# A change to a kernel

A Trainium2 kernel in Tile. Each change is traced through the code before it is run; then its result is given, and at the end why.

## The inputs

From the reference program:

~~~python
D_MODEL = 1024
BATCH = 1
SEQ = 2048
DEPTH = 1
GRID_W = 64
F32 = jnp.float32
EPS = 1e-6
HY_WIDTH = D_MODEL // 4
NA_HEAD_DIM = 64
NA_WIDTH = D_MODEL // 2
NA_HEADS = NA_WIDTH // NA_HEAD_DIM
POOL_WIDTH = D_MODEL // 4
POOL_WINDOWS = (2, 4, 8, 16)
POOL_GROUPS = len(POOL_WINDOWS)
POOL_GROUP_DIM = POOL_WIDTH // POOL_GROUPS
IN_WIDTH = 3 * HY_WIDTH + 3 * NA_WIDTH + POOL_WIDTH
SHORT_CONV = 3
FILTER_EMB = 33
FILTER_BANDS = (FILTER_EMB - 1) // 2
FILTER_HIDDEN = 64
DECAY_FAST = 0.3
DECAY_SLOW = 1.5
DECAY_TARGET = 1e-2
NA_KH_MAX = 8
NA_KW = 16
N_EXPERTS = 16
EC_CAPACITY = 2
EXPERT_FF = 2 * D_MODEL
kernel_name = 'hybrid_hyena_natten_pool_ecmoe_encoder'
_drawn_inputs = setup_inputs
def setup_inputs(seed: int = 0) -> dict:
    key = jax.random.key(seed)
    ks = jax.random.split(key, 24)
    n = lambda k, s, sc: jax.random.normal(k, s, F32) * sc
    gain = lambda k, s: 1.0 + 0.02 * jax.random.normal(k, s, F32)
    L_ = DEPTH
    return {
        'x': jax.random.normal(ks[0], (BATCH, SEQ, D_MODEL), F32),
        'norm1_g': gain(ks[1], (L_, D_MODEL)),
        'w_in': n(ks[2], (L_, D_MODEL, IN_WIDTH), D_MODEL ** -0.5),
        'hy_short_w': n(ks[3], (L_, SHORT_CONV, 3 * HY_WIDTH), SHORT_CONV ** -0.5),
        'hy_short_b': n(ks[4], (L_, 3 * HY_WIDTH), 0.02),
        'hy_f_w1': n(ks[5], (L_, FILTER_EMB, FILTER_HIDDEN), FILTER_EMB ** -0.5),
        'hy_f_b1': n(ks[6], (L_, FILTER_HIDDEN), 0.02),
        'hy_f_w2': n(ks[7], (L_, FILTER_HIDDEN, FILTER_HIDDEN), FILTER_HIDDEN ** -0.5),
        'hy_f_b2': n(ks[8], (L_, FILTER_HIDDEN), 0.02),
        'hy_f_wout': n(ks[9], (L_, FILTER_HIDDEN, 2 * HY_WIDTH), FILTER_HIDDEN ** -0.5),
        'hy_f_freq': gain(ks[10], (L_, FILTER_HIDDEN)),
        'hy_skip': n(ks[11], (L_, HY_WIDTH), 1.0),
        'na_rpb': n(ks[12], (L_, NA_HEADS, 2 * NA_KH_MAX - 1, 2 * NA_KW - 1), 0.02),
        'pool_w': n(ks[13], (L_, POOL_GROUPS, POOL_GROUP_DIM, POOL_GROUP_DIM), POOL_GROUP_DIM ** -0.5),
        'pool_scale': 1.0 + 0.1 * jax.random.normal(ks[14], (L_, POOL_WIDTH), F32),
        'mix_norm_g': gain(ks[15], (L_, D_MODEL)),
        'w_out': n(ks[16], (L_, D_MODEL, D_MODEL), D_MODEL ** -0.5),
        'norm2_g': gain(ks[17], (L_, D_MODEL)),
        'w_router': n(ks[18], (L_, D_MODEL, N_EXPERTS), D_MODEL ** -0.5),
        'w_gate': n(ks[19], (L_, N_EXPERTS, D_MODEL, EXPERT_FF), D_MODEL ** -0.5),
        'w_up': n(ks[20], (L_, N_EXPERTS, D_MODEL, EXPERT_FF), D_MODEL ** -0.5),
        'w_down': n(ks[21], (L_, N_EXPERTS, EXPERT_FF, D_MODEL), EXPERT_FF ** -0.5),
        'final_g': gain(ks[22], (D_MODEL,)),
    }
def setup_inputs(seed=0):
    import zlib
    import numpy as np
    out = dict(_drawn_inputs(seed))
    spreads = {}
    factors = {'hy_short_b': 3.504,
     'hy_f_b1': 3.81,
     'hy_f_b2': 3.735,
     'hy_f_freq': 4.953,
     'na_rpb': 4.748,
     'mix_norm_g': 3.292,
     'norm2_g': 4.972,
     'final_g': 2.827}
    for name, (base, spread) in spreads.items():
        noise = np.random.default_rng([zlib.crc32(name.encode()), seed]).standard_normal(out[name].shape)
        drawn = base * np.exp(spread * noise) if base else spread * noise
        out[name] = __import__('jax').numpy.asarray(drawn.astype(out[name].dtype))
    for name, factor in factors.items():
        out[name] = (out[name] * factor).astype(out[name].dtype)
    return out
~~~

## The kernel

This version passes the check below. Parts that the changes do not touch are left out, as marked.

~~~python
import contextlib
import itertools
import math
import numpy as np
import concourse.bass as bass
import concourse.tile as tile
from concourse import mybir
F = mybir.dt.float32
R = mybir.dt.float32r
BF = mybir.dt.bfloat16
I32 = mybir.dt.int32
U32 = mybir.dt.uint32
AF = mybir.ActivationFunctionType
OP = mybir.AluOpType
AX = mybir.AxisListType
PSUM = bass.MemoryType.PSUM
DRAM = bass.MemoryType.DRAM
L = 2048
D = 1024
EPS = 1e-6
NE = 16
CAP = 256
FF = 2048
BIG = 1.0e30
DIGITS = (4, 4, 4, 3)
MAGIC = 12582912.0
TWO_PI_BELOW = 6.283185
F1, F2, H1, HZ, HY = 0,0,0,0,0
def _parts(m):
    m = np.ascontiguousarray(m).astype(np.float32)
    h = ((m.view(np.uint32) + np.uint32(0x800)) & np.uint32(0xFFFFF000)).view(np.float32)
    return h, m - h
def _consts():
    c = {}
    c["ident"] = np.eye(128, dtype=np.float32)
    n1 = np.arange(128)
    n2 = np.arange(16)
    n = 16 * n1[:, None] + n2[None, :]
    j = np.arange(64)
    fwd = np.zeros((128, 16, 2, 64, 2))
    inv = np.zeros((64, 2, 16, 2, 128))
    for a in range(2):
        k1 = 2 * j + a
        th = 2.0 * np.pi * ((n[:, :, None] * k1[None, None, :]) % 4096) / 4096.0
        fwd[:, :, a, :, 0] = np.cos(th)
        fwd[:, :, a, :, 1] = -np.sin(th)
        tt = np.transpose(th, (2, 1, 0))
        inv[:, 0, :, a, :] = np.cos(tt) * (2.0 / 4096.0)
        inv[:, 1, :, a, :] = -np.sin(tt) * (2.0 / 4096.0)
    alt = 1.0 - 2.0 * (n1 % 2)
    fwd[:, :, 0, 0, 1] = alt[:, None]
    inv[0, 1, :, 0, :] = alt[None, :] * (2.0 / 4096.0)
    c["dft_f"] = np.stack(_parts(fwd.reshape(128, 16, 2, 128)), axis=2)
    c["dft_g"] = np.ascontiguousarray(fwd.reshape(128, 16, 2, 128)).astype(np.float32)
    c["dft_i"] = np.ascontiguousarray(inv.reshape(128, 16, 2, 128)).astype(np.float32)
    k2 = np.arange(16)
    ph = 2.0 * np.pi * ((n2[:, None] * k2[None, :]) % 16) / 16.0
    cs, sn = np.cos(ph), np.sin(ph)
    ph32 = 2.0 * np.pi * ((n2[:, None] * (1 + 2 * k2[None, :])) % 32) / 32.0
    c32, s32 = np.cos(ph32), np.sin(ph32)
    z = np.zeros((4, 2, 16, 2, 4, 16))
    iv = np.zeros((2, 4, 16, 4, 2, 16))
    for s in range(4):
        z[s, 0, :, 0, s, :] = cs
        z[s, 1, :, 0, s, :] = sn
        z[s, 0, :, 1, s, :] = -sn
        z[s, 1, :, 1, s, :] = cs
        iv[0, s, :, s, 0, :] = cs.T
        iv[1, s, :, s, 0, :] = -sn.T
        iv[0, s, :, s, 1, :] = sn.T
        iv[1, s, :, s, 1, :] = cs.T
    z0, iv0 = z.copy(), iv.copy()
    z0[0] = 0.0
# ... lines 74 to 108 left out
    edge = np.zeros((128, 2, 16), f32)
    for g, w in enumerate((2, 4, 8, 16)):
        rows = slice((g % 2) * 64, (g % 2) * 64 + 64)
        wr[rows, g // 2] = 1.0 / w
        for q in range(16):
            tt = q if q < 8 else L - 16 + q
            cnt = min(L, tt + w // 2) - max(0, tt - w // 2)
            edge[rows, g // 2, q] = f32(1.0) / f32(cnt)
    c["pool_e"] = np.concatenate([wr, edge.reshape(128, 32)], axis=1)
    p = np.arange(128)
    c["same_e"] = (p[:, None] % 16 == p[None, :] % 16).astype(f32)
    c["prev_e"] = ((p[:, None] % 16 == p[None, :] % 16) & (p[:, None] // 16 < p[None, :] // 16)).astype(f32)
    jt = np.array([[q * 4.0 ** (n - 1 - k) * 2.0 ** (-9 * ph) for q in range(4)]
                   for ph, n in enumerate(DIGITS) for k in range(n)], f32)
    c["search"] = np.tile(jt.reshape(1, -1), (128, 1))
    c["iota"] = np.tile(np.arange(256, dtype=f32)[None], (128, 1))
# ... lines 125 to 129 left out
def _layouts(a):
    f = np.zeros((128, 451), np.float32)
    f[0:33, 0:64] = a["hy_f_w1"][0]
    for h in range(2):
        r = slice(h * 64, h * 64 + 64)
        f[r, 64 + h * 64:128 + h * 64] = a["hy_f_w2"][0]
        f[r, 192:448] = a["hy_f_wout"][0][:, h * 256:h * 256 + 256]
        for q, n in enumerate(("hy_f_b1", "hy_f_b2", "hy_f_freq")):
            f[r, 448 + q] = a[n][0]
    g = np.zeros((128, 258), np.float32)
# ... lines 140 to 148 left out
    return {"par_f": f, "par_p": g, "par_h": h, "rpb_r": np.ascontiguousarray(rpb).reshape(120, 31)}
def _bc(ap, n, rows=128):
    return bass.AP(tensor=ap.tensor, offset=ap.offset, ap=[[0, rows], [1, n]])
class Trunk:
    def __init__(self, tc, i, o, c):
        self.tc, self.nc, self.i, self.o, self.c = tc, tc.nc, i, o, c
        self.n = 0
    def name(self, s):
        self.n += 1
        return f"{s}_{self.n}"
    def sb(self, pool, shape, tag, dt=F, bufs=None):
        kw = {} if bufs is None else {"bufs": bufs}
        return pool.tile(list(shape), dt, tag=tag, name=self.name(tag), **kw)
    def bank(self, tag, shape=(128, 512)):
        pool, bufs = self.psb[tag]
        return pool.tile(list(shape), F, tag=tag, name=self.name(tag), bufs=bufs)
    def rms(self, pool, ss, n, w):
        a = self.sb(pool, [128, w], f"rms_a{w}", bufs=2)
        self.nc.gpsimd.tensor_scalar(a, ss, 1.0 / n, EPS, op0=OP.mult, op1=OP.add)
        r = self.sb(pool, [128, w], f"rms_r{w}", bufs=2)
        self.nc.gpsimd.tensor_tensor(r, a, self.mhalf[:, 0:w], op=OP.pow)
        self.mark = self.nc.cur_bb.bb.instructions[-1]
        return r
    def split(self, hi, lo, src):
        self.nc.scalar.activation(hi, src, AF.Copy)
        self.nc.vector.tensor_tensor(lo, src, hi.bitcast(F), op=OP.subtract)
    def mm3(self, out, lh, ll, rh, rl, start, stop):
        mm = self.nc.tensor.matmul
        mm(out, lhsT=lh, rhs=rh, start=start, stop=False)
        mm(out, lhsT=lh, rhs=rl, start=False, stop=False)
        mm(out, lhsT=ll, rhs=rh, start=False, stop=stop)
    def prep(self, pool, early, chunk, out):
        nc = self.nc
        x = self.i["x"].rearrange("b s d -> (b s) d")
        th = self.sb(pool, [128, 8, 512], "hT_h", R, bufs=2)
        tl = self.sb(pool, [128, 8, 512], "hT_l", R, bufs=2)
        out[chunk] = th, tl
        for t in range(4):
            xt = self.sb(early, [128, D], "x0", bufs=4)
            nc.sync.dma_start(xt, x[(chunk * 4 + t) * 128:(chunk * 4 + t + 1) * 128])
            if chunk + t == 0:
                nc.sync.dma_start(self.g1, _bc(self.i["norm1_g"], D))
            sq = self.sb(pool, [128, D], "e2", BF, bufs=4)
            ss = self.sb(pool, [128, 1], "ss1", bufs=3)
            nc.scalar.activation(sq, xt, AF.Square, accum_out=ss)
            rs = self.rms(pool, ss, D, 1)
            nc.vector.scalar_tensor_tensor(xt, xt, rs, self.g1, op0=OP.mult, op1=OP.mult)
            for q in range(2):
                pt = self.bank("tp")
                for d in range(4):
                    dd = q * 4 + d
                    nc.tensor.transpose(pt[:, d * 128:(d + 1) * 128], xt[:, dd * 128:(dd + 1) * 128], self.ident)
                pv = pt.rearrange("p (d t) -> p d t", d=4)
                self.split(th[:, q * 4:q * 4 + 4, t * 128:(t + 1) * 128],
                           tl[:, q * 4:q * 4 + 4, t * 128:(t + 1) * 128], pv)
            yield
    def proj(self, pool, early):
        nc, i = self.nc, self.i
        w_in = i["w_in"][0].rearrange("(c p) n -> p c n", p=128)
        self.g1 = self.sb(early, [128, D], "g1", bufs=1)
        ht = {}
        for _ in self.prep(pool, early, 0, ht):
            pass
        groups = ((1, 2), (0, 9), (7, 8), (5, 6), (3, 4))
        for half, group in itertools.product(range(2), groups):
            if 3 in group:
                rows = slice(half * 16, half * 16 + 16)
                for k, (c0, k0, nk) in enumerate(self.CB):
                    nc.gpsimd.dma_start(self.Vc[k][rows], self.Vd.rearrange("(r c) n -> r c n", c=64)[rows, k0:k0 + nk])
            w = {}
            for s in group:
                wh, wl = [], []
                for q in range(2):
                    raw = self.sb(pool, [128, 4, 256], "w1_r", bufs=2)
                    nc.sync.dma_start(raw, w_in[:, q * 4:q * 4 + 4, s * 256:(s + 1) * 256])
                    h = self.sb(pool, [128, 4, 256], "w1_h", R, bufs=4)
                    l = self.sb(pool, [128, 4, 256], "w1_l", R, bufs=4)
                    self.split(h, l, raw)
                    wh += [h[:, d] for d in range(4)]
                    wl += [l[:, d] for d in range(4)]
                w[s] = wh, wl
            for ch in range(2):
                chunk = half * 2 + ch
                ahead = None
                if group == groups[-1] and chunk == 1 or group == groups[0] and ch == 0:
                    ahead = self.prep(pool, early, chunk + 1, ht)
                for s, m in itertools.product(group, range(2)):
                    if ahead:
                        next(ahead)
                    self.slab(pool, s, m, chunk, *w[s], *ht[chunk])
                    yield half, s
    def slab(self, pool, s, m, chunk, wh, wl, hh, hl):
        nc = self.nc
        pt = self.bank("mm")
        if s in (7, 8):
            for t2 in range(2):
                sl = slice((m * 2 + t2) * 128, (m * 2 + t2 + 1) * 128)
                for d in range(8):
                    self.mm3(pt[:, t2 * 256:(t2 + 1) * 256], hh[:, d, sl], hl[:, d, sl],
                             wh[d], wl[d], d == 0, d == 7)
            ev = self.sb(pool, [128, 2, 256], "e2", bufs=4)
            nc.scalar.activation(ev, pt.rearrange("p (a b) -> p a b", a=2), AF.Copy)
            t0 = (chunk * 4 + m * 2) * 128
            dst = self.Vd[t0:t0 + 256, (s - 7) * 256:(s - 6) * 256]
            nc.scalar.dma_start(dst.rearrange("(a p) n -> p a n", p=128), ev)
            return
        for d in range(8):
            self.mm3(pt, wh[d][:, m * 128:(m + 1) * 128], wl[d][:, m * 128:(m + 1) * 128],
                     hh[:, d, :], hl[:, d, :], d == 0, d == 7)
        tok = slice(chunk * 512, chunk * 512 + 512)
        if s in (3, 4):
            qh = self.sb(pool, [128, 4, 8, 16], "e2", R, bufs=4)
            ql = self.sb(pool, [128, 4, 8, 16], "e2", R, bufs=4)
            pv = pt.rearrange("p (r b c) -> p b r c", r=8, b=4)
            nc.scalar.activation(qh[:, 0:2], pv[:, 0:4:3], AF.Copy, scale=-0.125)
            nc.scalar.activation(qh[:, 2:4], pv[:, 1:3], AF.Copy, scale=-0.125)
            for k, b in enumerate(self.QB):
                nc.vector.scalar_tensor_tensor(ql[:, k], pv[:, b], -0.125, qh[:, k].bitcast(F),
                                               op0=OP.mult, op1=OP.subtract)
            r0 = (s - 3) * 256 + m * 128
            for eng, dst, src in ((nc.scalar, self.QHd, qh), (nc.gpsimd, self.QLd, ql)):
                eng.dma_start(dst[r0:r0 + 128, tok].bitcast(F), src.rearrange("p b r c -> p (b r c)").bitcast(F))
        elif s in (5, 6):
            kh = self.sb(pool, [128, 512], "e2", R, bufs=4)
            kl = self.sb(pool, [128, 512], "e2", R, bufs=4)
            self.split(kh, kl, pt)
            r0 = (s - 5) * 256 + m * 128
            nc.scalar.dma_start(self.KHd[r0:r0 + 128, tok].bitcast(F), kh.bitcast(F))
            nc.gpsimd.dma_start(self.KLd[r0:r0 + 128, tok].bitcast(F), kl.bitcast(F))
        else:
            ev = self.sb(pool, [128, 512], "e2", bufs=4)
            nc.scalar.activation(ev, pt, AF.Copy)
            r0 = (s if s < 3 else 3) * 256 + m * 128
            nc.scalar.dma_start(self.Ud[r0:r0 + 128, tok], ev)
    def filt(self, pool):
        nc, i, c = self.nc, self.i, self.c
        sb = lambda shape, tag, dt=F, bufs=1: self.sb(pool, shape, tag, dt, bufs)
# ... lines 286 to 288 left out
        nc.gpsimd.dma_start(pf, c["par_f"])
        if HZ + HY + F2 < 3:
            nc.gpsimd.dma_start(self.d3, c["dft_3"])
        if HZ + HY + F2 > 0:
            nc.gpsimd.dma_start(self.d2.bitcast(F), c["dft_2"])
        w1, w2, wo = pf[0:33, 0:64], pf[:, 64:192], pf[:, 192:448]
# ... lines 295 to 297 left out
        def sine(out, src, b):
            u, k, r = t2(), t2(), t2()
            nc.vector.tensor_scalar(u, src, par[:, b:b + 1], par[:, 3:4], op0=OP.add, op1=OP.mult)
            nc.vector.tensor_scalar(k, u, MAGIC, None, op0=OP.add)
            nc.vector.scalar_tensor_tensor(r, k, MAGIC, u, op0=OP.subtract, op1=OP.subtract, reverse1=True)
            nc.scalar.activation(out, r, AF.Sin, scale=TWO_PI_BELOW)
# ... lines 304 to 317 left out
        for q in range(8):
            n0 = 2 * q
            dec = t4([128, 2, 2, 256])
            nc.gpsimd.dma_start(dec, c["decay"][:, n0:n0 + 2])
            if F1:
                fm = sb([128, 2, 2, 2, 128], "f_dft", R, 2)
                nc.gpsimd.dma_start(fm.bitcast(F), c["dft_f"][:, n0:n0 + 2])
# ... lines 325 to 336 left out
            for a in range(2):
                eo, eh = t2((128, 2, 256), R), t2((128, 2, 256), R) if F1 else None
                nc.gpsimd.tensor_tensor(eo.bitcast(F), fb[0], fb[1], op=OP.subtract if a else OP.add)
                if F1:
                    self.split(eh, eo, eo.bitcast(F))
                pa = self.bank("tp", (128, 2, 256))
                for e in range(2):
                    if F1:
                        self.mm3(pa[:, e, :], fm[:, e, 0, a, :], fm[:, e, 1, a, :], eh[:, e, :], eo[:, e, :], True, True)
                    else:
# ... lines 347 to 349 left out
        for g4 in range(8):
            at, ah = t4([128, 4, 256], R), t4([128, 4, 256], R) if F2 else None
            nc.gpsimd.dma_start(at.bitcast(F), self.Fd[g4 * 4:g4 * 4 + 4].rearrange("g p n -> p g n"))
            if F2:
                self.split(ah, at, at.bitcast(F))
            ht = t4([128, 4, 256])
            for g2 in range(2):
                ph = self.bank("fl", (128, 2, 256))
                for e in range(2):
                    k, x = g2 * 2 + e, 0 if g4 + g2 + e else 2
                    if F2:
                        self.mm3(ph[:, e, :], self.d2[:, 0, x], self.d2[:, 1, x], ah[:, k, :], at[:, k, :], True, True)
                    else:
# ... lines 363 to 366 left out
    def to_groups(self, ev, dst, a, n0, pa):
        self.nc.scalar.activation(ev, pa, AF.Copy)
        v = dst.rearrange("(a g) (r n) c -> a (g r) n c", a=2, n=16)
        self.nc.scalar.dma_start(v[a, :, n0:n0 + 2, :], ev)
    def hyena(self, pool):
# ... lines 372 to 379 left out
        N = 1024
        def conv(t, y, part):
            u = t4([128, N + 2])
            a = part * N
            lo, hi = max(a - 1, 0), min(a + N + 1, L)
            if part == 0:
                nc.gpsimd.memset(u[:, 0:1], 0.0)
            else:
                nc.gpsimd.memset(u[:, N + 1:N + 2], 0.0)
            nc.gpsimd.dma_start(u[:, lo - a + 1:hi - a + 1], self.Ud[t * 128:(t + 1) * 128, lo:hi])
            nc.scalar.activation(y, u[:, 1:N + 1], AF.Identity, scale=sw[:, t, 1:2], bias=sbias[:, t:t + 1])
            nc.vector.scalar_tensor_tensor(y, u[:, 0:N], sw[:, t, 0:1], y, op0=OP.mult, op1=OP.add)
            nc.vector.scalar_tensor_tensor(y, u[:, 2:N + 2], sw[:, t, 2:3], y, op0=OP.mult, op1=OP.add)
# ... lines 393 to 402 left out
        for q in range(8):
            n0 = 2 * q
            if H1:
                fm = sb([128, 2, 2, 2, 128], "f_dft", R, 2)
                nc.gpsimd.dma_start(fm.bitcast(F), c["dft_f"][:, n0:n0 + 2])
# ... lines 408 to 411 left out
            for e in range(2):
                for h in range(2):
                    nc.tensor.transpose(pt[:, e, h, :], zs[h].rearrange("p (a b) -> p b a", b=16)[:, n0 + e, :], self.ident)
            if H1:
                zh, zl = t2(R), t2(R)
                self.split(zh, zl, pt.rearrange("p e h c -> p e (h c)"))
# ... lines 418 to 420 left out
            for a in range(2):
                pa = self.bank("tp", (128, 2, 256))
                for e in range(2):
                    if H1:
                        self.mm3(pa[:, e, :], fm[:, e, 0, a, :], fm[:, e, 1, a, :], zh[:, e, :], zl[:, e, :], True, True)
                    else:
# ... lines 427 to 429 left out
        for g4 in range(8):
            gr = slice(g4 * 4, g4 * 4 + 4)
            at, ah = t4([128, 4, 256], R), t4([128, 4, 256], R) if HZ else None
            nc.gpsimd.dma_start(at.bitcast(F), self.Zd[gr].rearrange("g p n -> p g n"))
            if HZ:
                self.split(ah, at, at.bitcast(F))
            h1 = t4([128, 4, 256])
# ... lines 437 to 451 left out
            for g2 in range(2):
                gs = slice(g2 * 2, g2 * 2 + 2)
                first = [g4 * 4 + g2 * 2 + e == 0 for e in range(2)]
                pz = self.bank("fl", (128, 2, 256))
                for e in range(2):
                    k, x = g2 * 2 + e, 2 if first[e] else 0
                    if HZ:
                        self.mm3(pz[:, e, :], self.d2[:, 0, x], self.d2[:, 1, x], ah[:, k, :], at[:, k, :], True, True)
                    else:
                        nc.tensor.matmul(pz[:, e, :], lhsT=self.d3[:, x], rhs=at[:, k, :].bitcast(F), start=True, stop=True)
                y, y1, yh = t2(R), t2(), t2(R) if HY else None
                yf = y.bitcast(F)
                nc.vector.tensor_tensor(yf, pz, h1[:, gs], op=OP.mult)
                for q in range(2):
                    i0, o0 = slice(q * 64, q * 64 + 64), slice(64 - q * 64, 128 - q * 64)
                    nc.vector.tensor_tensor(y1[o0], pz[i0], h2[i0, gs], op=OP.mult)
                nc.vector.scalar_tensor_tensor(yf, y1, self.sign, yf, op0=OP.mult, op1=OP.add)
                if HY:
                    self.split(yh, y, yf)
                pb = self.bank("tp", (128, 2, 256))
                for e in range(2):
                    x = 3 if first[e] else 1
                    if HY:
                        self.mm3(pb[:, e, :], self.d2[:, 0, x], self.d2[:, 1, x], yh[:, e, :], y[:, e, :], True, True)
                    else:
# ... lines 477 to 509 left out
    def pooling(self, pool):
# ... lines 511 to 521 left out
        N = 512
        W = N + 16
# ... lines 524 to 557 left out
    QB = (0, 3, 1, 2)
    CB = ((0, 0, 24), (16, 8, 32), (32, 24, 32), (48, 40, 24))
    RB = ((0, 0, 11), (8, 4, 15), (16, 12, 15), (24, 20, 12))
    def bias_tables(self, pool):
# ... lines 562 to 568 left out
        cols = (((0, 9, 8, 0, 0, 1), (9, 7, 7, -1, 8, 0)), ((0, 16, 16, -1, 8, 0),), ((0, 9, 8, -1, 8, 0), (9, 7, 0, 0, 9, 1)))
        for k, cb in enumerate((0, 1, 3)):
            nk = self.CB[cb][2]
            nc.sync.dma_start(self.Cd[k].rearrange("q (x r) c -> (q x) (r c)", x=8), big[:, 0:15 * nk])
            yield
            for h in range(2):
                dst = self.Ce[k].rearrange("v q (x r) -> (v q x) r", x=4)[h * 512:h * 512 + 512]
                nc.sync.dma_start(dst.rearrange("(p x) r -> p x r", x=4),
                                  big[:, None, 0:22 * nk].to_broadcast([128, 4, 22 * nk]))
                yield
        for k, cb in enumerate((0, 1, 3)):
            nk = self.CB[cb][2]
            dst, src = self.Cd[k], self.Nd
            for q0, n, w, ws, d, ds in cols[k]:
                nc.sync.dma_start(
                    bass.AP(tensor=dst.tensor, offset=dst.offset + q0 * 120 * nk + w, ap=[[120 * nk + ws, n], [nk, 120], [1, 16]]),
                    bass.AP(tensor=src.tensor, offset=src.offset + d, ap=[[ds, n], [31, 120], [1, 16]]))
            yield
        for k, cb in enumerate((0, 1, 3)):
            nk = self.CB[cb][2]
            src = self.Cd[k]
            nc.sync.dma_start(self.Ce[k][:, :, 28 * nk:60 * nk],
                              bass.AP(tensor=src.tensor, offset=src.offset, ap=[[4 * nk, 8], [60 * nk, 32], [1, 32 * nk]]))
            yield
    def load_bias(self, tb, hg, rb, cb):
        k = (0, 1, 1, 2)[cb]
        row = 4 * self.CB[cb][2]
        src = self.Ce[k]
        parts = (((0, 4, 0, 1, 4, 0, 0, 11), (4, 4, 4, 0, 4, 1, 0, 15)), ((0, 4, 4, 0, 0, 1, 0, 15),), (),
                 ((5, 3, 5, 1, 7, 0, 3, 12),))[rb]
        for q0, n, v, vs, a, as_, d, nr in parts:
            self.nc.sync.dma_start(
                tb[q0 * 16:(q0 + n) * 16, d * row:(d + nr) * row],
                bass.AP(tensor=src.tensor, offset=src.offset + (v * 32 + hg) * 22 * row + a * row,
                        ap=[[vs * 32 * 22 * row + as_ * row, n], [44 * row, 16], [1, nr * row]]))
    def attention(self, kpool, get_pool):
# ... lines 605 to 613 left out
        def chunks_of(rb, wide):
            nkr, nkc = self.RB[rb][2], 32 if wide else 24
            rc = 5 if nkr == 15 and not wide else 4
            chunks = [(x, min(rc, nkr - x)) for x in range(0, nkr, rc)]
            full = sum(n == rc for x, n in chunks)
            parts = [(0, full, rc * nkc)]
            if full < len(chunks):
                parts.append((full, len(chunks), chunks[-1][1] * nkc))
            return chunks, parts
        def load(u):
            hg, rb, g = units[u]
            _, k0, nkr = self.RB[rb]
            src = lambda d, a, b: d[hg * 256:hg * 256 + 256].rearrange("(h p) t -> p h t", p=64)[:, :, a:b].bitcast(F)
            k = None
            if g == 0:
                k = kb([128, 4, 960], "at_k", R, 2)
                have = 0
                if rb:
                    _, p0, pn = self.RB[rb - 1]
                    have = (p0 + pn - k0) * 64
                    nc.gpsimd.tensor_copy(k[:, :, 0:have], keys[0][:, :, (k0 - p0) * 64:pn * 64])
                keys[0] = k
                for half, d in ((0, self.KHd), (1, self.KLd)):
                    nc.sync.dma_start(k[half * 64:half * 64 + 64, :, have:nkr * 64].bitcast(F),
                                      src(d, k0 * 64 + have, (k0 + nkr) * 64))
            q1 = kb([128, 4, 256], "at_q1", R, 2)
            q2 = low[u % 2]
# ... lines 641 to 643 left out
            for cb in (1,) if g else (0, 3):
                if rb == 0:
                    bias[cb] = kb([128, 60 * self.CB[cb][2]], f"at_t{cb}")
                self.load_bias(bias[cb], hg, rb, cb)
            return k, q1, q2
        def load_values(u):
            hg, rb, g = units[u]
            k0 = self.RB[rb][1]
            chunks, parts = chunks_of(rb, g)
            vs = []
            for cb in self.QB[g * 2:g * 2 + 2]:
                nkc = self.CB[cb][2]
                src = self.Vc[cb].rearrange("r c n -> (r c) n")[:, hg * 256:hg * 256 + 256]
                values = lambda t0, n, p: src[t0:t0 + n * p].rearrange("(i p) n -> p i n", p=p)
                if g:
                    if rb == 0:
                        wide[cb] = sb([128, 8, 256], f"at_vw{cb}")
                        nc.sync.dma_start(wide[cb], values(0, 8, 128))
                    v = wide[cb][:, k0 // 4:min(k0 // 4 + 4, 8)]
                else:
                    v = sb([128, 3, 256], "at_v", F, 2)
                    for ca, cz, rows in parts:
                        nc.sync.dma_start(v[0:rows, ca:cz, :], values((k0 + chunks[ca][0]) * nkc, cz - ca, rows))
                vs.append(v)
            return vs
# ... lines 669 to 672 left out
        mark = nc.cur_bb.bb.instructions[-1]
        for u, (hg, rb, g) in enumerate(units):
            (k, q1, q2), vs = ahead
            if g == 0:
# ... lines 677 to 683 left out
            else:
                tabs = bias
            _, k0, nkr = self.RB[rb]
            nkc = 32 if g else 24
            nk = nkr * nkc
            first = 12 * nkc if rb == 3 else 0
            chunks, parts = chunks_of(rb, g)
            for j, cb in enumerate(self.QB[g * 2:g * 2 + 2]):
                c0, kc0, _ = self.CB[cb]
                v = vs[j]
                mins = sb([128, 4], "at_min", F, 2)
                po = self.bank("o", (128, 2, 128))
                qs = slice(j * 128, j * 128 + 128)
                for h in range(4):
                    ps = self.bank("s")
                    kv = kst[:, h, 0:nkr * 64].rearrange("p (r c) -> p r c", c=64)[:, :, kc0:kc0 + nkc]
                    out = ps[:, 0:nk]
                    nc.tensor.matmul(out, lhsT=q1[:, h, qs], rhs=kv, start=True, stop=False)
                    nc.tensor.matmul(out, lhsT=q2[:, h, qs], rhs=kv, start=False, stop=True)
                    s = sb([128, 480], "at_s", F, 5)
                    grid = lambda x: x.rearrange("p (r c) -> p r c", c=nkc)
                    tv = tabs[min(cb, 1) if g else cb][:, first:first + 4 * nk].rearrange("p (r h c) -> p r h c", h=4, c=nkc)[:, ::-1, h, ::-1]
                    nc.vector.tensor_tensor_reduce(out=grid(s[:, 0:nk]), in0=grid(out), in1=tv, scale=1.0, scalar=3.0e38,
                                                   op0=OP.add, op1=OP.min, accum_out=mins[:, h:h + 1])
# ... lines 708 to 715 left out
                    for (ca, cz, rows) in parts:
                        if step % 2 == 0:
                            nc.vector.tensor_copy(p[0:rows, ca:cz], pt[0:rows, ca:cz])
                        else:
                            nc.scalar.activation(p[0:rows, ca:cz], pt[0:rows, ca:cz], AF.Copy)
                    step += 1
                    if h % 2 == 0:
                        even = p
                    else:
                        for ci, (x, n) in enumerate(chunks):
                            for hh, pp in ((h - 1, even), (h, p)):
                                nc.tensor.matmul(po[hh % 2 * 64:hh % 2 * 64 + 64, h // 2, :],
                                                 lhsT=v[0:n * nkc, ci, hh * 64:hh * 64 + 64], rhs=pp[0:n * nkc, ci, :],
                                                 start=ci == 0, stop=ci == len(chunks) - 1)
                    if h == 3:
                        nc.scalar.activation(o[:, :, :, c0:c0 + 16], po.rearrange("p a (r c) -> p a r c", r=8), AF.Copy)
                        if g and j:
                            dst = self.Yad[hg * 256:hg * 256 + 256, rb * 512:rb * 512 + 512]
                            last = u + 1 == len(units)
# ... lines 735 to 743 left out
                            eng = nc.sync if last else nc.gpsimd
                            for q, b in enumerate(self.QB):
                                eng.dma_start(dst[:, :, self.CB[b][0]:self.CB[b][0] + 16],
                                                    rt[q * 4:q * 4 + 4].rearrange("p (r c) -> p r c", r=8))
                    yield
    def load_wo(self, pool):
# ... lines 750 to 758 left out
        for c in range(17):
# ... lines 760 to 764 left out
            for k in range(c * 2, c * 2 + 2):
                if k < 32:
                    d, ns = k // 4, slice(k % 4 * 256, k % 4 * 256 + 256)
                    raw = sb([128, 256], "wo_raw", F, 2)
                    nc.gpsimd.dma_start(raw, wsrc[:, d, ns])
                    queue.append((raw, d, ns))
            yield
    def mix(self, pool, chunk, bufs=1):
# ... lines 773 to 775 left out
        ml = sb([128, 8, 256], "mx_l", R)
        tok = slice(chunk * 256, chunk * 256 + 256)
        pss = self.bank("s")
        for gi, (src, c, n) in enumerate(self.mixers):
            total = None
            for k in range(0, n, 2):
# ... lines 782 to 784 left out
                if n == 4:
                    for half in range(2):
                        nc.sync.dma_start(sq[half * 64:half * 64 + 64],
                                          bass.AP(tensor=self.Rd.tensor, offset=self.Rd.offset + (k * 2 + half) * L + chunk * 256,
                                                  ap=[[0, 64], [2 * L, 2], [1, 256]]))
                    nc.vector.tensor_tensor(y, y, sq, op=OP.mult)
                self.split(mh[:, c + k:c + k + 2], ml[:, c + k:c + k + 2], y)
                nc.scalar.activation(sq, y, AF.Square)
                if total is not None:
                    nc.vector.tensor_tensor(sq, sq, total, op=OP.add)
                total = sq
# ... lines 796 to 799 left out
        ss = sb([128, 6], "mx_ss", F, 2)
        for gi, (src, c, n) in enumerate(self.mixers):
            nc.scalar.activation(ss[:, gi * 2:gi * 2 + 2], pss[:, gi * 2:gi * 2 + 2], AF.Copy, scale=1.0 / (n * 128))
        return mh, ml, self.rms(pool, ss, 1, 6)
    def out_proj(self, pool, ready):
# ... lines 805 to 818 left out
        def route(chunk, tiles, xh, xl, rs):
            nt, cols = len(tiles), slice(tiles[0] * 128, (tiles[-1] + 1) * 128)
            pr = self.bank("o")
            if chunk * 2 + tiles[0] < 15:
# ... lines 823 to 842 left out
            nc.vector.tensor_reduce(mx[:, 0, 0:nt], e[:, 0:nt], axis=AX.X, op=OP.max)
            for k, t in enumerate(tiles):
                nc.vector.tensor_scalar(e[:, k], e[:, k], mx[:, 0, k:k + 1], rs[t], op0=OP.subtract, op1=OP.mult)
                nc.scalar.activation(e[:, k], e[:, k], AF.Exp, accum_out=mx[:, 1, k:k + 1])
            nc.vector.reciprocal(mx[:, 2, 0:nt], mx[:, 1, 0:nt])
            for k, t in enumerate(tiles):
                nc.vector.tensor_scalar(aff[:, t, chunk, :], e[:, k], mx[:, 2, k:k + 1], None, op0=OP.mult)
        for chunk in range(8):
# ... lines 851 to 856 left out
            for t in range(2):
                ti = chunk * 2 + t
                rows = slice(ti * 128, ti * 128 + 128)
                ts = slice(t * 128, t * 128 + 128)
                xt = sb([128, D], "wo_x", F, 3)
                nc.sync.dma_start(xt, x[rows])
                for n in range(2):
                    ns = slice(n * 512, n * 512 + 512)
                    for gi, (src, c, k) in enumerate(self.mixers):
                        pt = self.bank("mm")
                        for d in range(c, c + k):
# ... lines 868 to 874 left out
                    self.split(xh[:, n * 4:n * 4 + 4, ts], xl[:, n * 4:n * 4 + 4, ts], pt)
                nc.gpsimd.dma_start(self.Acc[rows], xt)
                hr = sb([128, D], "wo_hr", F, 2)
                ss = sb([128, 1], "wo_ss", F, 2)
# ... lines 879 to 884 left out
                nc.vector.scalar_tensor_tensor(hr, xt, rs[t], g2, op0=OP.mult, op1=OP.mult)
                nc.sync.dma_start(self.Hr[rows, 0:D], hr)
            dst = self.Hr[chunk * 256:chunk * 256 + 256, D:D + NE]
            nc.sync.dma_start(dst.rearrange("(h p) e -> p h e", p=128), aff[:, :, chunk, :])
# ... lines 889 to 891 left out
    def top_tokens(self, pool):
# ... lines 893 to 897 left out
        def digits(ph):
            raw = sb([128, 256], "tk_raw", I32, 1)
            low = 30 - 2 * sum(DIGITS[:ph + 1])
            nc.vector.tensor_scalar(raw, aff, low, (1 << 2 * DIGITS[ph]) - 1, op0=OP.logical_shift_right, op1=OP.bitwise_and)
            yield
            d = sb([128, 256], "tk_d", BF, 2)
            nc.vector.tensor_scalar(d, raw, 2.0 ** (-9 * ph), None, op0=OP.mult)
            part.append(d)
            yield
# ... lines 907 to 909 left out
        r = 0
        for ph, n in enumerate(DIGITS):
            if ph == 0:
                v = part[0]
# ... lines 914 to 954 left out
        part = []
        for k, m in enumerate((gt, eq)):
            run = sb([128, 256], f"tk_run{k}")
            nc.vector.tensor_tensor_scan(run, m, zero, off[:, k:k + 1], op0=OP.add, op1=OP.add)
# ... lines 959 to 966 left out
    def experts(self, pool):
# ... lines 968 to 983 left out
        def weights(src):
            raw = sb(list(src.shape), "mo_raw", F, 3)
            nc.sync.dma_start(raw, src)
            h = sb(list(src.shape), "mo_wh", R, 3)
            l = sb(list(src.shape), "mo_wl", R, 3)
            self.split(h, l, raw)
            return h, l
# ... lines 991 to 1014 left out
        def lookahead(e):
# ... lines 1016 to 1019 left out
            for h in range(2):
                for q in range(2):
                    pt = self.bank("tp", (128, 4, 128))
                    for d in range(4):
                        dd = q * 4 + d
                        nc.tensor.transpose(pt[:, d, :], xg[h][:, dd * 128:(dd + 1) * 128], self.ident)
                    sl = (slice(None), slice(q * 4, q * 4 + 4), slice(h * 128, h * 128 + 128))
                    self.split(xh[sl], xl[sl], pt)
                    self.first = nc.cur_bb.bb.instructions[-1]
# ... lines 1029 to 1034 left out
        for e in range(NE):
# ... lines 1036 to 1038 left out
            for f in range(8):
                if e == 0 and f == 1:
                    late.close()
                    late.enter_context(self.tc.issue_after(first))
                if e == 1 and f == 0:
                    late.close()
                acc = []
                for src in (wg, wu):
                    w, wlo = weights(src[e, :, :, f * 256:f * 256 + 256])
                    pt = self.bank("mm", (128, 2, 256))
                    for m in range(2):
                        ms = slice(m * 128, m * 128 + 128)
                        for d in range(8):
                            self.mm3(pt[:, m, :], w[:, d, ms], wlo[:, d, ms], xh[:, d, :], xl[:, d, :], d == 0, d == 7)
# ... lines 1053 to 1056 left out
                self.split(hh[:, f * 2:f * 2 + 2], hl[:, f * 2:f * 2 + 2], s)
                if f == 3 and e + 1 < NE:
                    nxt = lookahead(e + 1)
            po = [[self.bank("mm") for n in range(2)] for h in range(2)]
            for u in range(8):
                w, wlo = weights(wd[e, :, u * 2:u * 2 + 2, :])
                for h in range(2):
                    for n in range(2):
                        for d in range(2):
                            dd = u * 2 + d
                            ts = slice(h * 128, h * 128 + 128)
                            ns = slice(n * 512, n * 512 + 512)
                            self.mm3(po[h][n], hh[:, dd, ts], hl[:, dd, ts], w[:, d, ns], wlo[:, d, ns], dd == 0, dd == 15)
            last = e == NE - 1
            if last:
                self.final_all(pool, gf, out)
            for h in range(2):
                off = bass.IndirectOffsetOnAxis(ap=idx[:, h:h + 1].bitcast(U32), axis=0)
                y = sb([128, D], "mo_y", F, 2)
                if not last:
                    for n in range(2):
                        nc.scalar.activation(y[:, n * 512:n * 512 + 512], po[h][n], AF.Copy, scale=gate[:, h:h + 1])
                    nc.gpsimd.indirect_dma_start(out=self.Acc, out_offset=off, in_=y, in_offset=None, compute_op=OP.add)
                else:
                    xa = sb([128, D], "mo_xa", F, 2)
                    nc.gpsimd.indirect_dma_start(out=xa, out_offset=None, in_=self.Acc, in_offset=off)
                    for n in range(2):
                        ns = slice(n * 512, n * 512 + 512)
                        nc.vector.scalar_tensor_tensor(xa[:, ns], po[h][n], gate[:, h:h + 1], xa[:, ns],
                                                       op0=OP.mult, op1=OP.add)
                    self.final_norm(pool, y, xa, gf)
                    nc.gpsimd.indirect_dma_start(out=out, out_offset=off, in_=y, in_offset=None)
    def final_norm(self, pool, y, x, gf):
        ss = self.sb(pool, [128, 1], "fn_ss", bufs=2)
        self.nc.scalar.activation(y, x, AF.Square, accum_out=ss)
        rs = self.rms(pool, ss, D, 1)
        self.nc.vector.scalar_tensor_tensor(y, x, rs, gf, op0=OP.mult, op1=OP.mult)
    def final_all(self, pool, gf, out):
        for t in range(16):
            rows = slice(t * 128, t * 128 + 128)
            x = self.sb(pool, [128, D], "mo_xa", bufs=2)
            self.nc.sync.dma_start(x, self.Acc[rows])
            y = self.sb(pool, [128, D], "mo_y", bufs=2)
            self.final_norm(pool, y, x, gf)
            self.nc.sync.dma_start(out[rows], y)
    def run(self, stages=("all",), dbg=None):
        tc, nc = self.tc, self.nc
        from contextlib import ExitStack
        with ExitStack() as st:
            pool = lambda name, **k: st.enter_context(tc.tile_pool(name=name, bufs=1, **k))
            dr = pool("dram", space=DRAM)
            cp = pool("consts")
            dt = lambda n, s, d=F: dr.tile(list(s), d, name=n)
            self.Ud = dt("Ud", [1024, L])
            self.Vd = dt("Vd", [L, 512])
            self.Vc = [dt(f"Vc{k}", [32, cb[2], 512]) for k, cb in enumerate(self.CB)]
            self.QHd, self.QLd, self.KHd, self.KLd = [dt(n, [512, L], R) for n in ("QHd", "QLd", "KHd", "KLd")]
            self.Fd, self.Hd, self.Zd, self.Bd = [dt(n, [32, 128, 256]) for n in ("Fd", "Hd", "Zd", "Bd")]
# ... lines 1115 to 1117 left out
            self.mixers = ((self.Yhd, 0, 2), (self.Yad, 2, 4), (self.Ypd, 6, 2))
            self.Cd = [dt(f"Cd{k}", [16, 120, n]) for k, n in enumerate((24, 32, 24))]
            self.Nd = dt("Nd", [120, 31])
            self.Acc = dt("Acc", [L, D])
            self.Hr = dt("Hr", [L, D + NE])
            self.ident = cp.tile([128, 128], F, name="ident")
            nc.sync.dma_start(self.ident, self.c["ident"])
            self.ones = cp.tile([128, 1], F, name="ones")
            nc.vector.memset(self.ones, 1.0)
            self.mhalf = cp.tile([128, 16], F, name="mhalf")
            nc.vector.memset(self.mhalf, -0.5)
            self.sign = cp.tile([128, 1], F, name="sign")
            nc.gpsimd.memset(self.sign[0:64], -1.0)
            nc.gpsimd.memset(self.sign[64:128], 1.0)
            self.Ce = [dt(f"Ce{k}", [8, 32, 88 * n]) for k, n in enumerate((24, 32, 24))]
            def psum(name, **bufs):
                p = tc.alloc_tile_pool(name=name, bufs=1, space=PSUM, reuse_waits="tile")
                self.psb.update({k: (p, v) for k, v in bufs.items()})
                return p
            def sbuf(name, side):
                return tc.alloc_tile_pool(name=name, bufs=1, side=side, reuse_waits="tile")
            def steps(gen, n=None):
                for _ in gen:
                    if n is not None:
                        n -= 1
                        if n == 0:
                            return True
                return False
            self.psb = {}
            left, right = "left", "right"
            psf = psum("psum_f", fl=2)
            psa = psum("psum_a", mm=3, tp=3)
            proj = sbuf("proj", left)
            fpool = sbuf("filt", right)
            if HZ + HY + F2 < 3:
                self.d3 = self.sb(proj, [128, 4, 128], "d3")
            if HZ + HY + F2 > 0:
                self.d2 = self.sb(proj, [128, 2, 4, 128], "d2", R)
            side, bias = self.filt(fpool), self.bias_tables(fpool)
            mark = kpool = hy = None
            n = 0
            for half, s in self.proj(proj, fpool):
                n += 1
                if not half:
                    mark = mark or self.mark
                    with tc.issue_after(mark):
                        steps(side, 1)
                        if n > 10 and n % 2 == 0:
                            steps(bias, 1)
                    continue
                if hy is None and s == 0:
                    steps(side)
                    steps(bias)
                    fpool.release()
                    hpool = sbuf("hyena", right)
                    hy, side = self.hyena(hpool), self.pooling(hpool)
                    n = 0
                if hy is not None and kpool is None:
                    n += 1
                    if n > 8:
                        steps(side, 1)
                    if not steps(hy, 3):
                        steps(side)
                        hpool.release()
                        kpool = sbuf("attnk", right)
            psa.release()
            psf.release()
            psa = psum("psum_b", s=3, tp=3, o=2)
            pools = {}
            def left_pools():
                proj.release()
                pools["wo"] = sbuf("wo", left)
                pools["early"] = sbuf("early", left)
                pools["attn"] = sbuf("attn", left)
                return pools["attn"]
            at = self.attention(kpool, left_pools)
            n = 0
            for _ in at:
                n += 1
                if n == 2:
                    wo = self.load_wo(pools["wo"])
                elif n > 9:
                    with tc.issue_after(self.mark_act), tc.issue_after(self.mark_dve):
                        if n % 6 == 0:
                            steps(wo, 1)
                        if n == 108:
                            ready = self.mix(pools["early"], 0)
            steps(wo)
            psa.release()
            kpool.release()
            pools["attn"].release()
            psa = psum("psum_c", mm=4, tp=2, s=1, o=1)
            tpool = sbuf("topk", right)
            self.jt = self.sb(tpool, [128, sum(DIGITS), 4], "search")
            nc.scalar.dma_start(self.jt, self.c["search"].rearrange("p (r q) -> p r q", q=4))
            self.slot = self.sb(tpool, [128, 256], "slot")
            self.masks = []
            for n in ("same_e", "prev_e"):
                raw = self.sb(tpool, [128, 128], "tk_raw", bufs=1)
                nc.scalar.dma_start(raw, self.c[n])
                m = self.sb(tpool, [128, 128], n, BF)
                nc.vector.tensor_copy(m, raw)
                self.masks.append(m)
            opool = sbuf("outp", right)
            self.out_proj(opool, ready)
            opool.release()
            pools["early"].release()
            pools["wo"].release()
            self.top_tokens(tpool)
            psa.release()
            psa = psum("psum_d", mm=6, tp=2)
# ... lines 1229 to 1233 left out
_INS = ["x", "norm1_g", "w_in", "hy_short_w", "hy_short_b", "hy_f_w1", "hy_f_b1", "hy_f_w2", "hy_f_b2",
        "hy_f_wout", "hy_f_freq", "hy_skip", "na_rpb", "pool_w", "pool_scale", "mix_norm_g", "w_out",
        "norm2_g", "w_router", "w_gate", "w_up", "w_down", "final_g"]
def kernel(**inputs):
# ... lines 1238 to 1242 left out
    for n in _INS:
        a = np.ascontiguousarray(inputs[n])
        arrays[f"in_{n}"] = a
        i[n] = nc.dram_tensor(f"in_{n}", a.shape, mybir.dt.from_np(a.dtype), kind="ExternalInput").ap()
    arrays.update({f"c_{n}": a for n, a in (_consts() | _layouts(inputs)).items()})
    for n in [n[2:] for n in arrays if n.startswith("c_")]:
        a = arrays[f"c_{n}"]
        c[n] = nc.dram_tensor(f"c_{n}", a.shape, mybir.dt.from_np(a.dtype), kind="ExternalInput").ap()
    o = nc.dram_tensor("out_0", (1, L, D), F, kind="ExternalOutput").ap()
# ... lines 1252 to 1256 left out
~~~

## The check

Each version is built for the chip and then run in the instruction-level simulator with its race detector on. The run must end, and the outputs must be finite and agree with the reference within bounds. A version can fail by a data race, a semaphore race, a deadlock, NaN or inf, wrong values, a read of memory that it has not written, or a refusal by the build. The simulator fills memory that was never written with NaN and refuses most reads of bytes that still belong to an earlier tile. Tile gives a tile its slot at its first write; tiles of one tag take their slots in the order in which the code first writes them, while other ready work may be reordered; a deadlock over slots is found when the kernel is built. The race detector takes semaphore waits and drains, with what follows from them, as order. Queue order serves between TensorE's matmuls and transposes, except in the row-tile case below; on another engine it does not order a compute instruction's write after an earlier compute instruction's read, whatever the distance. It also counts as data races, when nothing orders them, two engines on one PSUM bank and 32-partition quadrant, reads included; two matmuls from different row tiles of one tiling mode into one bank and quadrant; and two Pool instructions in which different Q7 cores both read or both write the same 16 partitions, the cores being counted from each operand's start partition. A wait on an engine's compute instruction covers its earlier compute instructions. Most reads of SBUF or PSUM bytes last written under another tensor's name are refused, padding included.

## Change 1, to the kernel above

~~~diff
--- before.py
+++ after.py
@@ -25,7 +25,7 @@
 DIGITS = (4, 4, 4, 3)
 MAGIC = 12582912.0
 TWO_PI_BELOW = 6.283185
-F1, F2, H1, HZ, HY = 0,0,0,0,0
+F1, F2, H1, HZ, HY = 0, 0, 0, 0, 0
 def _parts(m):
     m = np.ascontiguousarray(m).astype(np.float32)
     h = ((m.view(np.uint32) + np.uint32(0x800)) & np.uint32(0xFFFFF000)).view(np.float32)
@@ -211,10 +211,8 @@
             pass
         groups = ((1, 2), (0, 9), (7, 8), (5, 6), (3, 4))
         for half, group in itertools.product(range(2), groups):
-            if 3 in group:
-                rows = slice(half * 16, half * 16 + 16)
-                for k, (c0, k0, nk) in enumerate(self.CB):
-                    nc.gpsimd.dma_start(self.Vc[k][rows], self.Vd.rearrange("(r c) n -> r c n", c=64)[rows, k0:k0 + nk])
+            if 3 in group and not half:
+                self.copy_values(half)
             w = {}
             for s in group:
                 wh, wl = [], []
@@ -237,6 +235,10 @@
                         next(ahead)
                     self.slab(pool, s, m, chunk, *w[s], *ht[chunk])
                     yield half, s
+    def copy_values(self, half):
+        rows = slice(half * 16, half * 16 + 16)
+        for k, (c0, k0, nk) in enumerate(self.CB):
+            self.nc.gpsimd.dma_start(self.Vc[k][rows], self.Vd.rearrange("(r c) n -> r c n", c=64)[rows, k0:k0 + nk])
     def slab(self, pool, s, m, chunk, wh, wl, hh, hl):
         nc = self.nc
         pt = self.bank("mm")
@@ -1180,6 +1182,7 @@
                         steps(side)
                         hpool.release()
                         kpool = sbuf("attnk", right)
+            self.copy_values(1)
             psa.release()
             psf.release()
             psa = psum("psum_b", s=3, tp=3, o=2)
~~~

### Trace

1. The diff, hunk by hunk.
 - `F1, F2, H1, HZ, HY`: only spaces are added, and the five values stay 0.
 - In `proj`, the inline copy of `Vd` into the four `Vc[k]` is replaced by `if 3 in group and not half: self.copy_values(half)`. It touches DRAM tiles `Vd` and `Vc0..Vc3` and the gpsimd DMA queue.
 - A new method `copy_values(half)` holds `rows = slice(half * 16, half * 16 + 16)` and the loop of four DMAs.
 - In `run`, `self.copy_values(1)` is placed after the `for half, s in self.proj(...)` loop and before `psa.release()`. No SBUF, PSUM bank, pool tag or explicit semaphore is touched.

2. The constants. The tuple unpacks to 0,0,0,0,0 as before. `HZ + HY + F2 < 3` is still true, so `d3` is made and `d2` is not. No branch changes. This closes at once.

3. The method body. The old text used `nc`, `self.Vc`, `self.Vd`, `self.CB` and `half`. The new one uses `self.nc` and the parameter `half`. `self.nc` is set in `__init__`, and `Vd` and `Vc` are set in `run` before either call. `c0` stays unused. Every name resolves.

4. Do the two calls cover the same rows as before? `product(range(2), groups)` reached `3 in group` twice: with half 0 (rows 0..15) and with half 1 (rows 16..31).
 - Now half 0 gives `not half` true and calls `copy_values(0)`.
 - Half 1 skips the call, and `run` supplies `copy_values(1)`, rows 16..31.
 - `Vc[k]` has shape `[32, nk, 512]`, so 0..15 and 16..31 fill it exactly. The column windows are 0:24, 8:40, 24:56 and 40:64, all within c=64.
 The same eight DMAs exist, with no row missing and none written twice.

5. Is `Vd` fully written where each copy stands? The writer is `slab` for s in (7, 8): `t0 = (chunk * 4 + m * 2) * 128`, 256 tokens per call, 256 columns per s.
 - Half 0: chunks 0 and 1, m 0 and 1 give t0 = 0, 256, 512, 768, so tokens 0..1023, that is rows 0..15 at 64 tokens each. The groups run (1,2), (0,9), (7,8), (5,6), (3,4), so these writes precede `copy_values(0)`.
 - Half 1: chunks 2 and 3 give t0 = 1024, 1280, 1536, 1792, so tokens 1024..2047, rows 16..31. They are traced in the third group of half 1, and the loop ends two groups later. `copy_values(1)` comes after that.
 Columns (s-7)*256 give 0..255 and 256..511, all 512. The reads find their data written under the name `Vd`.

6. Does something order the scalar-queue stores before the gpsimd-queue copy? The Trainium skill's DMA page says that the same queue or engine does not order a dependent DMA and that only the full completion count does. The kernel writes no wait by hand. `Vd` and `Vc` come from `dr.tile(...)`, in a pool of space DRAM, so the dependency tracking by tile history inserts the wait from each `nc.scalar.dma_start(dst..., ev)` to the copy. The later place in the trace keeps this a read after write in program order. No hand-written count has to be adjusted.

7. Could a reader of `Vc` now be traced before its last write, so that the wait would become a write-after-read and stale bytes would be read? The printed readers are in `load_values`: `src = self.Vc[cb].rearrange(...)`, loaded with `nc.sync.dma_start(wide[cb], values(0, 8, 128))` and `nc.sync.dma_start(v[...], ...)`. The wide load at rb == 0 takes 8*128 = 1024 positions of a 32*32 grid, so it needs rows 16..31 from the first wide unit on.
 `attention` is a generator. `at = self.attention(kpool, left_pools)` stands after `self.copy_values(1)`, and its body runs only at `for _ in at`. Even the first `load_values` is traced after the copy.

8. Is there another consumer of `Vc` inside the loop, in `hyena`, `pooling`, `filt` or `bias_tables`, which `steps` advances there? Their printed lines use `Ud`, `Fd`, `Zd`, `Cd`, `Ce` and `Nd`; none names `Vc` or `Vd`. Parts of them are left out and are not guessed at. The printed uses point only to attention.

9. Does `Vd` get overwritten between the old place and the new one? The later slabs of half 1 are s = 5, 6, 3, 4, writing `KHd`, `KLd`, `QHd` and `QLd`. The last writer of `Vd` rows 16..31 stays the s = 8 slab. No change of contents.

10. Marks taken from `cur_bb.bb.instructions[-1]`. `self.mark` is set inside `rms`, directly after its pow instruction, and `mark = mark or self.mark` is fixed in half 0, so the moved DMAs cannot become that mark. In `attention`, `mark = nc.cur_bb.bb.instructions[-1]` follows lines 669 to 672, which are left out. The value used afterwards, `(k, q1, q2), vs = ahead`, shows that loads come before the loop. Those loads are traced after the copy, so their place relative to the mark is unchanged. Nor does the copy stand inside an `issue_after` block: those in the proj loop cover only `steps`, and the new call is outside them.

11. Can the late copy make a cycle? The copy waits for the scalar DMAs of `ev`, which wait for matmuls of group (7,8). It needs no SBUF slot and no pool. `left_pools` calls `proj.release()`, whose slots wait for accessors of proj tiles; the copy accesses none. The attention sync loads wait for the copy, and the copy waits for nothing in attention. Even if gpsimd work from hyena, such as `nc.gpsimd.dma_start(u[...], self.Ud...)`, sits ahead in the queue, it depends on projection results and not on attention. No arrow returns.

12. DMA legality. Source and destination are both DRAM, both F, with runs of 512 floats. With nk = 32 one DMA has 16*32 = 512 runs of 2 KiB, the same shape as before. There is no cast, no PSUM operand and no partition stepping. The 16 KiB descriptor carveout sees the same transfers.

13. Overlap with the earlier copy: `copy_values(0)` writes rows 0..15 and `copy_values(1)` rows 16..31 of the same tile. The bytes are disjoint, and a dependence added by tracking would only point forward.

14. Weighing. No fault was met. The riskiest new access is the sync read of `Vc` rows 16..31 by the first wide load, now traced soon after the write. It is closed by `self.copy_values(1)` standing before `at = self.attention(kpool, left_pools)`, with `Vc` a tracked DRAM tile. What changes is timing only, perhaps a later start of attention. The forecast is that the version passes, with the left-out generator lines as the remaining doubt.

Verdict before the run: it passes the check (chance of passing: 93 in 100).

### Result

The version passed the check.

## Why change 1 passed

A near version produced NaN or inf:

~~~text
NonfiniteError: Vd_61 has 49152 nan elements, 25%
~~~

From that version to this one:

~~~diff
--- before.py
+++ after.py
@@ -1181,7 +1181,7 @@
                     if not steps(hy, 3):
                         steps(side)
-                        self.copy_values(1)
                         hpool.release()
                         kpool = sbuf("attnk", right)
+            self.copy_values(1)
             psa.release()
             psf.release()
~~~

The placement of `self.copy_values(1)` is the fragile point. It reads `Vd` rows 16 to 31, whose last writers are the s = 7 and s = 8 slabs of chunks 2 and 3. Placed after the whole `self.proj(...)` loop, it follows every one of them in the code, so Tile can turn the store and copy into an ordered read after write.

The near version called it where `steps(hy, 3)` first returns false, a place set by the hyena's yields, not by `Vd`. The message fits the first copy, k = 0: 16 rows * 24 columns * 512 = 196608 elements, of which 49152 are 25%. In the order of `itertools.product(group, range(2))`, that is 8 rows * 24 * 256: the s = 8 columns of chunk 3, not yet written after its two s = 7 slabs. This is likely the 14th trip counted from the first s = 0 of half 1; the yield count is not printed.

Tile orders a read only after writes already in the code, so the later s = 8 stores cannot serve it. The rule comes from the code order and Tile's access tracking; the message shows the unwritten bytes. A chip run of the near version is not run.

The trace in hindsight. The forecast was right. Step 5 decided it: it lists the s = 7 and s = 8 writers of tokens 1024 to 2047 and puts the call after them; step 7 adds that the attention reads are traced later. Step 12's "16*32 = 512 runs of 2 KiB" counts runs of the access pattern's last dim. In memory, with all 512 columns taken, the nk positions of a row adjoin on both sides, so for nk = 32 the bytes lie in 16 contiguous stretches of 64 KiB; the step's conclusion does not depend on which is counted. Step 6 rests on Tile tracking DRAM tiles, and steps 8 and 10 partly on left-out lines. The pass settles for the simulator that no left-out line needed the copy earlier. The trace did not consider the call inside the hyena branch.

To carry over. When a copy out of a DRAM tile is moved in a kernel that interleaves generators, check that the new place follows the last slab that writes the copied rows and columns, and does not hang on when another generator happens to finish.
